# A change to a kernel

A Trainium2 kernel in raw Bass. Each change is traced through the code before it is run; then its result is given, and at the end why.

## The inputs

From the reference program:

~~~python
D_MODEL = 2048
BATCH = 1
SEQ = 256
DEPTH = 1
D_MIX = D_MODEL
D_FOURIER = D_MIX // 2
N_FOURIER_GROUPS = 4
FOURIER_GROUP = D_FOURIER // N_FOURIER_GROUPS
D_MLSTM = D_MIX - D_FOURIER
N_MLSTM_HEADS = 4
HEAD_V = D_MLSTM // N_MLSTM_HEADS
HEAD_QK = HEAD_V // 2
D_QK = N_MLSTM_HEADS * HEAD_QK
N_GATES = 4 * N_MLSTM_HEADS
D_IN = D_FOURIER + 2 * D_QK + 2 * D_MLSTM + N_GATES
CHUNK = 64
D_FF = 5632
CONV_W = 3
N_MOD = 6
EPS = 1e-6
M_INIT = -1e30
SSM_WIDTH = 1024
SSM_GROUP = 16
SSM_GROUPS = SSM_WIDTH // SSM_GROUP
SSM_STATE = 64
DT_MIN = 1e-3
DT_MAX = 1e-1
N_HEADS = 16
N_KV = 4
HEADS_PER_KV = N_HEADS // N_KV
HEAD_DIM = 64
CMP_LEN = 32
CMP_STRIDE = 16
CMP_HID = 256
SEL_BLOCK = 64
N_SEL = 16
WINDOW = 512
Q_BLOCK = 128
SEL_FORCE = 1e4
NEG_INF = -1e30
N_BUCKETS = 32
MAX_DIST = 1024
Q_COLS = N_HEADS * HEAD_DIM
KV_COLS = N_KV * HEAD_DIM
NSA_GATE_COLS = 3 * N_HEADS
IN_COLS = SSM_WIDTH + Q_COLS + 6 * KV_COLS + NSA_GATE_COLS + 2 * D_MODEL
def setup_inputs(seed=0):
    out = dict(first_inputs(seed))
    for name, value in second_inputs(seed + 1).items():
        if name != "x":
            out[name + "_2"] = value
    return out
def setup_inputs(seed=0):
    import zlib
    import numpy as np
    out = dict(_drawn_inputs(seed))
    spreads = {}
    factors = {'norm1_w': 6.776,
     'mlstm_norm_w': 8.0,
     'norm2_w': 7.417,
     'b_conv': 7.484,
     'ssm_a_re_2': 200.0,
     'cmp_pos_2': 6.415,
     'ffn2_post_g_2': 3.473,
     'ssm_a_im_2': 31.44,
     'ssm_log_dt_2': 33.72,
     'ssm_b_re_2': 43.624,
     'ssm_b_im_2': 43.52,
     'ssm_c_re_2': 43.784,
     'ssm_c_im_2': 43.64}
    for name, (base, spread) in spreads.items():
        noise = np.random.default_rng([zlib.crc32(name.encode()), seed]).standard_normal(out[name].shape)
        drawn = base * np.exp(spread * noise) if base else spread * noise
        out[name] = jnp.asarray(drawn.astype(out[name].dtype))
    for name, factor in factors.items():
        out[name] = (out[name] * factor).astype(out[name].dtype)
    return out
~~~

## The kernel

This version passes the check below. Parts that the changes do not touch are left out, as marked.

~~~python
import math
from contextlib import ExitStack
import numpy as np
import concourse.bass as bass
from concourse import mybir
F32 = mybir.dt.float32
F32R = mybir.dt.float32r
ACT = mybir.ActivationFunctionType
ALU = mybir.AluOpType
AX = mybir.AxisListType
ds = bass.ds
P = 128
T = 256
# ... lines 14 to 61 left out
def build(nc, I, out):
    plan = stream_plan()
    ctx = ExitStack()
    def sem(name):
        return ctx.enter_context(nc.semaphore(name))
# ... lines 67 to 69 left out
        at = here[0] if at is None else at
# ... lines 71 to 81 left out
    OV = here[0]
    hid_hi = sb("hid_hi", 24 * T, F32R)
    hid_lo = sb("hid_lo", 24 * T, F32R)
    FN = here[0]
    f_nat = sb("f_nat", MT * D)
    RB = here[0]
    row = sb("row", D)
# ... lines 89 to 95 left out
    TT = here[0]
# ... lines 97 to 137 left out
    pt2 = sb("pt2", 28 * T, at=OV)
# ... lines 139 to 177 left out
    bt = sb("bt", 2 * 512, at=OV + 36864)
    cc = sb("cc", 2 * 4 * P, at=OV + 40960)
    cw = sb("cw", 2 * 512, at=OV + 45056)
    trig = sb("trig", 512, at=FN)
    sine = sb("sine", 2 * 512, at=FN + 2048)
    cosine = sb("cosine", 2 * 512, at=FN + 6144)
    rot_r = sb("rot_r", 512, at=FN + 10240)
    rot_i = sb("rot_i", 512, at=FN + 12288)
    ct = sb("ct", 4 * P, at=FN + 14336)
    backs = sb("backs", 4 * 512, at=RB)
    z_r = sb("z_r", 512, at=TT)
    z_i = sb("z_i", 512, at=TT + 2048)
# ... lines 190 to 193 left out
    ps = ctx.enter_context(nc.psum_tensor("ps", [P, 8 * 512], F32))
# ... lines 195 to 208 left out
    names = """const_in tab_in tab_ready raw_turned cols_made c_in csilu_made mod_made x_in
# ... lines 210 to 222 left out
        cc_made rot_made xs_made sg_in glu_a glu_e glu_r wo_sum wo_hi mixed_made
        """.split()
    S = {n: sem(n) for n in names}
# ... lines 226 to 232 left out
    def bank(b, a=0, n=512, parts=P):
        return ps[0:parts, b * 512 + a:b * 512 + a + n]
    def chunk(t, k, m=None):
        t, at = (t[0], 2 * k * T + t[1]) if isinstance(t, tuple) else (t, k * T)
        return t[:, at:at + T] if m is None else t[:, at + m * P:at + (m + 1) * P]
# ... lines 238 to 297 left out
        def tiles(w, off=0):
# ... lines 299 to 363 left out
    def _(pool):
# ... lines 365 to 415 left out
        def spread_row(src, at=0):
# ... lines 417 to 479 left out
        def spread_b(c):
            if c:
                pool.wait_ge(S["bt_made"], 2 * c)
            for v in range(2):
                for jj in range(4):
                    for g in range(2):
                        at = v * 512 + jj * P + 32 * jj + 16 * g
                        last = pool.tensor_copy(bn[64 * g:64 * g + 64, at:at + 16],
                                                bc[64 * g:64 * g + 64, v * 512 + (4 * c + jj) * 16:v * 512 + (4 * c + jj + 1) * 16])
# ... lines 489 to 492 left out
        for pr in range(16):
# ... lines 494 to 498 left out
            for k, (w, z) in enumerate(((cosine, z_r), (sine, z_i), (cosine, z_i), (sine, z_r))):
# ... lines 500 to 535 left out
    def rows_cols(half, m, n=0, width=HALF, swapped=False):
        at = m * HALF + n * 512
        return ps[:, ds(2048 - half * 2048 + at if swapped else half * 2048 + at, width)]
# ... lines 539 to 543 left out
    def pair_banks(pb, s):
        return ps[:, (pb + 2 * s) * 512:(pb + 2 * s + 2) * 512].rearrange("p (a v t) -> p a v t", v=2, t=T)
# ... lines 546 to 587 left out
        last = chunks - 2
# ... lines 589 to 624 left out
    def gate_rows(pe, n, b, wg):
        for k in range(KC):
            wh, wl = (w[:, k * n:(k + 1) * n] for w in wg)
            pe.matmul(bank(b, 0, T, n), wh, chunk(xt_hi, k), start=k == 0, stop=False)
            pe.matmul(bank(b, 0, T, n), wh, chunk(xt_lo, k), start=False, stop=False)
            last = pe.matmul(bank(b, 0, T, n), wl, chunk(xt_hi, k), start=False, stop=k == KC - 1)
# ... lines 631 to 640 left out
    def _(act):
# ... lines 642 to 691 left out
        def scaled_hi(n, g, gain):
            act.wait_ge(S["norm_turned"], 8 * n + g + 1)
            for k in range(2):
                c = 2 * g + k
                last = act.activation(chunk(xt_hi, c), bank(turn_bank(n, g), k * T, T), ACT.Copy,
# ... lines 697 to 897 left out
        def waves(pr):
# ... lines 899 to 902 left out
            link.then(act.activation(sine[:, at], trig[:, :], ACT.Sin, scale=6.283185))
            link.then(act.activation(trig[:, :], trig[:, :], ACT.Abs))
            act.activation(cosine[:, at], trig[:, :], ACT.Sin, scale=-6.283185,
                           bias=par[:, 16 * ST:16 * ST + 1]).then_inc(S["cos_made"], 1)
        def take_b(pr):
# ... lines 908 to 910 left out
            act.activation(bt[:, pr % 2 * 512:(pr % 2 + 1) * 512], bank(4), ACT.Copy).then_inc(S["bt_copied"], 1)
        def finish_y(c):
# ... lines 913 to 915 left out
            act.activation(chunk(ps_hi, c), v, ACT.Copy).then_inc(S["y_hi"], 1)
        def tile_out(t):
            act.wait_ge(split_used, plan["in2"][1] + t + 3)
            src = bank(TILE_BANK[t % 3], 0, T)
            if t < 28:
                last = act.activation(chunk(pt2, t), src, ACT.Copy, scale=DH ** -0.5 if 8 <= t < 16 else 1.0)
            else:
                if t >= 32:
                    act.wait_ge(sg_sent[t % 4], 16 * ((t - 28) // 4))
                last = act.activation(chunk(sg_out, t % 4), src, ACT.Sigmoid)
            last.then_inc(S["tile_copied"], 1)
        def send_gate(t):
            act.wait_ge(S["tile_copied"], 20 + t + 1)
            act.dma_start(sg_dram[t - 28], chunk(sg_out, t % 4)).then_inc(sg_sent[t % 4], 16)
# ... lines 930 to 1063 left out
    def _(dve):
# ... lines 1065 to 1109 left out
        def scaled_lo(n, g, gain):
            dve.wait_ge(S["norm_hi"], 8 * n + g + 1)
            for k in range(2):
                c = 2 * g + k
                last = dve.scalar_tensor_tensor(out=chunk(xt_lo, c), in0=bank(turn_bank(n, g), k * T, T),
                                                scalar=cols[:, gain + c:gain + c + 1], in1=chunk(xt_hi, c).bitcast(F32),
# ... lines 1116 to 1207 left out
        def ffn(n, boundary, after, scaled=nothing, rs_ready=nothing):
# ... lines 1209 to 1358 left out
        two = lambda a: a.rearrange("h (d t) -> h d t", d=2)
        for u in range(16):
# ... lines 1361 to 1370 left out
            elif u == 6:
                dve.wait_ge(S["gt_made"], 1)
                dve.wait_ge(S["const_in"], 32)
                for k in range(4):
                    last = dve.tensor_scalar(grow[:, k * T:(k + 1) * T], ps[0:4, 2560 + k * T:2560 + (k + 1) * T],
# ... lines 1376 to 1577 left out
                    take_post(e, 0)
                elif u == 14:
                    weigh_post(e, 0, n_rows)
            return after
        ffn(0, enter_ffn0, after_ffn0)
        ffn(1, enter_ffn1, after_post(4, 4, "down11"), scaled_ffn1, take_ffn1)
        pc = lambda i: par[:, i * ST:(i + 1) * ST]
        a_im = cols[:, C_AIM:C_AIM + ST]
        tt = lambda o, a, b, op: dve.tensor_tensor(o, a, b, op)
        def rates():
            link.then(dve.memset(par[:, 16 * ST:16 * ST + 1], math.pi / 2))
            link.then(dve.tensor_scalar(pc(1), cols[:, C_ARE:C_ARE + ST], -1e-4, None, ALU.min))
            dve.wait_ge(S["p_act"], 1)
            dve.tensor_tensor(pc(2), pc(1), pc(0), ALU.mult).then_inc(S["p_dve"], 1)
            tt(pc(8), pc(1), pc(1), ALU.mult)
            tt(pc(9), a_im, a_im, ALU.mult)
            link.then(tt(pc(3), a_im, pc(0), ALU.mult))
            c1 = 6.28125
            c2 = math.floor((TWO_PI - c1) * 2 ** 20) / 2 ** 20
            c3 = TWO_PI - c1 - c2
            tt(pc(8), pc(8), pc(9), ALU.add)
            link.then(dve.tensor_scalar(pc(10), pc(3), 1 / TWO_PI, ROUND, ALU.mult, ALU.add))
            link.then(dve.tensor_scalar(pc(10), pc(10), ROUND, None, ALU.subtract))
            for c in (c1, c2, c3):
                link.then(dve.scalar_tensor_tensor(out=pc(3), in0=pc(10), scalar=-c, in1=pc(3), op0=ALU.mult, op1=ALU.add))
            link.then(dve.tensor_scalar(pc(5), pc(3), 1 / TWO_PI, 0.5, ALU.mult, ALU.min))
            dve.tensor_scalar(pc(5), pc(5), -0.5, None, ALU.max).then_inc(S["p_dve"], 1)
            dve.reciprocal(pc(9), pc(8))
        def drives():
            dve.wait_ge(S["p_act"], 3)
            link.then(dve.tensor_scalar(pc(7), pc(7), -1.0, 1.0, ALU.mult, ALU.add))
            tt(pc(6), pc(6), pc(4), ALU.mult)
            link.then(tt(pc(7), pc(7), pc(4), ALU.mult))
            link.then(dve.tensor_scalar(pc(7), pc(7), -1.0, None, ALU.add))
            tt(pc(10), pc(7), pc(1), ALU.mult)
            tt(pc(11), pc(6), a_im, ALU.mult)
            tt(pc(12), pc(6), pc(1), ALU.mult)
            link.then(tt(pc(13), pc(7), a_im, ALU.mult))
            tt(pc(10), pc(10), pc(11), ALU.add)
            link.then(tt(pc(12), pc(12), pc(13), ALU.subtract))
            tt(pc(14), pc(10), pc(9), ALU.mult)
            link.then(tt(pc(15), pc(12), pc(9), ALU.mult))
        def angle(pr):
            if pr:
                dve.wait_ge(S["cos_made"], pr)
            for e in range(2):
                last = dve.tensor_scalar(trig[:, e * T:(e + 1) * T], trow[:, :],
                                         pc(5)[:, 2 * pr + e:2 * pr + e + 1], ROUND, ALU.mult, ALU.add)
            link.then(last)
            link.then(dve.tensor_scalar(trig[:, :], trig[:, :], ROUND, None, ALU.subtract))
            for e in range(2):
                part = slice(e * T, (e + 1) * T)
                last = dve.scalar_tensor_tensor(out=trig[:, part], in0=trow[:, :],
                                                scalar=pc(5)[:, 2 * pr + e:2 * pr + e + 1],
                                                in1=trig[:, part], op0=ALU.mult, op1=ALU.subtract)
            last.then_inc(S["ang_made"], 1)
        def make_c(c):
            dve.wait_ge(S["cc_made"], c + 1)
            if c:
                dve.wait_ge(S["y_made"], 2 * c)
            cr, ci = bank(5, 0, P), bank(5, P, P)
            f = [pc(14 + v)[:, 4 * c:4 * c + 4].unsqueeze(2).to_broadcast([P, 4, 32]) for v in range(2)]
            b3 = lambda a: a.rearrange("p (j n) -> p j n", n=32)
            t = [ct[:, k * P:(k + 1) * P] for k in range(4)]
            for o, a, b in ((0, cr, 0), (1, ci, 1), (2, cr, 1), (3, ci, 0)):
                last = tt(b3(t[o]), b3(a), f[b], ALU.mult)
            link.then(last)
            tt(t[0], t[0], t[1], ALU.subtract)
            link.then(tt(t[2], t[2], t[3], ALU.add))
            for k, (a, sign) in enumerate(((t[0], 1.0), (t[2], -1.0))):
                for jj in range(4):
                    at = k * 512 + jj * P + jj * 32
                    last = dve.scalar_tensor_tensor(out=cw[:, at:at + 32], in0=a[:, jj * 32:(jj + 1) * 32], scalar=sign,
                                                    in1=cmask[:, :], op0=ALU.mult, op1=ALU.mult)
            last.then_inc(S["cw_made"], 1)
            dve.wait_ge(S["cw_made"], c + 1)
        def turn_in(pr):
            at = slice(pr % 2 * 512, (pr % 2 + 1) * 512)
            dve.wait_ge(S["bu_made"], pr + 1)
            dve.wait_ge(S["cos_made"], pr + 1)
# ... lines 1658 to 1667 stand in the diff
            link.then(tt(rot_i[:, :], rot_i[:, :], z_i[:, :], ALU.subtract))
            for src, dst in ((rot_r, z_r), (rot_i, z_i)):
                for e in range(2):
                    j = 2 * pr + e
                    last = dve.tensor_tensor_scan(dst[:, e * T:(e + 1) * T], pc(4)[:, j:j + 1].to_broadcast([P, T]),
                                                  src[:, e * T:(e + 1) * T], 0.0, ALU.mult, ALU.add)
            last.then_inc(S["scan_made"], 1)
        def sum_y(c):
            dve.wait_ge(S["y_made"], 2 * c + 2)
            if c >= 2:
                dve.wait_ge(S["y_lo"], c - 1)
            dve.scalar_tensor_tensor(out=hval[:, c % 2 * T:(c % 2 + 1) * T], in0=chunk(pt2, c),
                                     scalar=cols[:, C_SD + c:C_SD + c + 1], in1=bank(7, 0, T),
                                     op0=ALU.mult, op1=ALU.add).then_inc(S["y_sum"], 1)
        def rest_y(c):
            dve.wait_ge(S["y_hi"], c + 1)
            rest(chunk(ps_lo, c), hval[:, c % 2 * T:(c % 2 + 1) * T], chunk(ps_hi, c), S["y_lo"])
        def swap_keys(br):
            src = pt2[:, (20 + 4 * br) * T:(22 + 4 * br) * T]
            dve.tensor_copy(swp[0:64, br * 512:(br + 1) * 512], src[64:128, :])
            dve.tensor_copy(swp[64:128, br * 512:(br + 1) * 512], src[0:64, :]).then_inc(S["swapped"], 1)
        def blocks(x):
            raw = (raw_k, raw_v)[x]
            for g in range(NKV):
                src = pt2[g % 2 * 64:g % 2 * 64 + 64, (16 + 2 * x + g // 2) * T:(17 + 2 * x + g // 2) * T]
                tok = src.rearrange("p (i l two) -> p two l i", l=8, two=2)
                pos = pos_t[g % 2 * 64:g % 2 * 64 + 64, :].rearrange("p (l two) -> p two l", two=2)
                for two in range(2):
                    dst = raw[two * 64:two * 64 + 64, :].rearrange("p (l c) -> p l c", c=60)
                    for lh in range(2):
                        last = dve.tensor_tensor(
                            dst[:, 8 * lh:8 * lh + 8, 15 * g:15 * g + 15], tok[:, two, :, lh:lh + 15],
                            pos[:, two, 8 * lh:8 * lh + 8].unsqueeze(2).to_broadcast([64, 8, 15]), ALU.add)
            last.then_inc(S["raw_made"], 1)
        for t in range(60):
            if t == 0:
                split("in2", 0, 0, 0)
                post_tail(4, 4, 0.5, "down11")
                for q in range(4):
                    new_x(4, q)
                dve.sem_inc(S["x_made"], 1)
                split("in2", 0, 0, 1)
                total(5, 2, 2)
                mean_square()
                norm_scale(5)
                for g in range(8):
                    scaled_lo(3, g, C_MP)
            elif t < 28 and t > 1:
                split("in2", 0, 0, t)
            elif t >= 28:
                split("gg", 0, 0, t - 28)
            if t == 0:
                continue
            if t == 1:
                dve.wait_ge(S["wg_split_hi"], 2)
                dve.tensor_tensor(wg2_lo[:, :], wg_raw[:, :], wg2_hi[:, :].bitcast(F32), ALU.subtract).then_inc(S["wg_split"], 1)
            elif t == 3:
                rates()
                dve.wait_ge(S["pos_made"], 1)
                dve.tensor_copy(pos_t[:, :], bank(5, 0, 32)).then_inc(S["pos_copied"], 1)
            elif t == 5:
                drives()
                link.then(dve.memset(cw[:, :], 0.0))
            elif t == 6:
                dve.wait_ge(S["s5_in"], 16 * N_S5)
                angle(0)
                copy_gate_rows(dve, 48, 7, 1)
            elif t == 7:
                angle(1)
            elif t == 57:
                dve.wait_ge(S["tile_copied"], 48)
                dve.wait_ge(S["bn_made"], 8)
                for br in range(2):
                    swap_keys(br)
            for s in range(16):
                at = slot_start(s)
                if t == at + 1:
                    turn_in(s)
                elif t == at + 2:
                    scans(s)
# ... lines 1748 to 1914 left out
    def _(pe):
        pe.sem_inc(split_used, 2)
        def wide_steps(dst, at, ks):
            for k in ks:
                wh, wl = (w[:, at + k * P:at + (k + 1) * P] for w in (w_hi, w_lo))
                if k == KC - 1:
                    pe.matmul(dst[:, T:2 * T], wl, chunk(xt_hi, k), start=False, stop=False)
                    last = pe.matmul(dst, wh, both(k), start=False, stop=True)
                else:
                    pe.matmul(dst, wh, both(k), start=k == 0, stop=False)
                    last = pe.matmul(dst[:, T:2 * T], wl, chunk(xt_hi, k), start=False, stop=False)
# ... lines 1926 to 1929 left out
        def tile_unit(name, per_body, i, u, dst, xh=xt_hi, xl=xt_lo, k0=0, n=KC, w0=0, waits=True, done=True,
# ... lines 1931 to 1934 left out
            for k in range(n):
# ... lines 1936 to 1938 left out
                pe.matmul(dst, wh, chunk(xh, k0 + k), start=start and k == 0, stop=False)
                pe.matmul(dst, wh, chunk(xl, k0 + k), start=False, stop=False)
                last = pe.matmul(dst, wl, chunk(xh, k0 + k), start=False, stop=stop and k == n - 1)
# ... lines 1942 to 1944 left out
        def pair_tile(split_index, tile, dst, xh, xl, b):
            pe.wait_ge(split_made, split_index + 1)
            at = b * UNIT + tile * P
            for k in range(8):
                wh, wl = (w[:, at + k * T:at + k * T + P] for w in (w_hi, w_lo))
                pe.matmul(dst, wh, chunk(xh, k), start=k == 0, stop=False)
                pe.matmul(dst, wh, chunk(xl, k), start=False, stop=False)
                last = pe.matmul(dst, wl, chunk(xh, k), start=False, stop=k == 7)
            if tile:
                last.then_inc(split_used, 1)
        def rows_half(name, per_half, half, u0, split0, xh=xt_hi, xl=xt_lo, swapped=False, hid_base=None,
                      units=None, ready=None, quarters=False, after=nothing):
            for c in units or range(per_half):
# ... lines 1958 to 1963 left out
                if quarters and c == per_half - 1:
                    for n in range(2):
                        for kk in range(2):
                            k, at = 2 * c + kk, u % 2 * UNIT + kk * HALF + n * 512
                            wh, wl = (w[:, at:at + 512] for w in (w_hi, w_lo))
                            for m in range(MT):
                                dst = rows_cols(half, m, n, 512)
                                pe.matmul(dst, chunk(xh, k, m), wh, start=False, stop=False)
                                pe.matmul(dst, chunk(xh, k, m), wl, start=False, stop=False)
                                last = pe.matmul(dst, chunk(xl, k, m), wh, start=False, stop=kk == 1)
                        last.then_inc(split_used if n else S["quarter"], 1)
                    continue
                for kk in range(2):
                    k = 2 * c + kk
                    for m in range(MT):
                        a, b = chunk(xh, k, m), chunk(xl, k, m)
# ... lines 1980 to 2033 left out
        def narrow_part(name, u, dst, ks, norm_index, done=False):
            pe.wait_ge(split_made, plan[name][1] + u + 1)
            for k in ks:
# ... lines 2037 to 2040 left out
                pe.matmul(dst, wh, chunk(xt_hi, k), start=k == 0, stop=False)
                pe.matmul(dst, wh, chunk(xt_lo, k), start=False, stop=False)
                last = pe.matmul(dst, wl, chunk(xt_hi, k), start=False, stop=k == KC - 1)
# ... lines 2044 to 2110 left out
        def weigh_unit(b, weight, unit, start, stop):
            for j in range(4):
                part = unit[j // 2] if isinstance(unit, tuple) else unit[:, j // 2 * HALF:(j // 2 + 1) * HALF]
                last = pe.matmul(ps[32 * j:32 * j + 32, b * 512:(b + 1) * 512], weight.to_broadcast([P, 32]),
# ... lines 2115 to 2169 left out
        for k in range(4):
            for m in range(MT):
                last = pe.transpose(ps[0:4, 2560 + k * T + m * P:2560 + k * T + (m + 1) * P],
# ... lines 2173 to 2198 left out
        def four1(g):
            if g >= 2:
                pe.wait_ge(S["four1_copied"], g - 1)
            for m in range(MT):
                for k in range(2):
                    last = pe.matmul(bank(g % 2, m * T, T), chunk(projt, 2 * g + k, m),
# ... lines 2205 to 2216 left out
                four1(g + 1)
            scale_units((0, 3, 6, 8)[g], (3, 3, 2, 2)[g])
            pe.wait_ge(S["four1_copied"], g + 1)
            for c in range(2):
                for v, (at, n) in enumerate(((0, P + 1), (P + 1, P - 1))):
                    for m in range(MT):
                        a = m * 512 + v * T + c * P
                        last = pe.matmul(bank(4 + g, c * T + at, n), four[:, a:a + P],
                                         dft2[:, m * T + at:m * T + at + n], start=m == 0, stop=m == 1)
            last.then_inc(S["four2"], 1)
            if g == 0:
                turn_sum(3, 0, 0, 4)
        pe.wait_ge(S["mod_made"], 4)
        pe.wait_ge(S["const_in"], 32)
        def scores(h):
            if h:
                pe.wait_ge(S["arg_made"], h)
            pe.matmul(bank(3), sel1[:, h * P:(h + 1) * P], rows1[:, 1024:1536], start=True,
                      stop=True).then_inc(S["bcast_made"], 1)
            for s in range(2):
                last = pe.matmul(bank(4 + h % 2, s * T, T), chunk(projt, 12 + h, s), chunk(projt, 8 + h),
                                 start=True, stop=True)
            last.then_inc(S["score_made"], 1)
        scores(0)
        for h in range(HEADS1):
            if h < HEADS1 - 1:
                scores(h + 1)
                scale_units(10 + 2 * h, 2)
            pe.wait_ge(S["pt_made"], h + 1)
            if h:
                pe.wait_ge(S["num_taken"], h)
            for d in range(2):
                for m in range(MT):
                    keys = [s for s in range(2) if (s <= m if d == 0 else s >= m)]
                    for s in keys:
                        x = 2 * d + s
                        last = pe.matmul(bank(NUM[2 * d + m], 0, 257), pt1[:, x * T + m * P:x * T + (m + 1) * P],
                                         v_one[:, s * 1028 + h * 257:s * 1028 + (h + 1) * 257],
                                         start=s == keys[0], stop=s == keys[-1])
            last.then_inc(S["num_made"], 1)
        turn_sum(2, 0, 1, 5)
        pe.wait_ge(S["mod_made"], 5)
        pe.wait_ge(S["num_taken"], 4)
        at_out1 = plan["out1"][1]
        rows_half("out1", 8, 0, 0, at_out1, units=range(2), ready=S["mix_lo"])
        pe.wait_ge(S["h_done"], 1)
        for g in range(4):
            for k in range(2):
                for m in range(MT):
                    c = 2 * g + k
                    last = pe.transpose(bank(4 + g, k * T + m * P, P),
                                        h_nat[:, m * 1024 + c * P:m * 1024 + (c + 1) * P], ident[:, :])
            last.then_inc(S["ym_turned"], 1)
        rows_half("out1", 8, 0, 0, at_out1, units=range(2, 8), ready=S["mix_lo"])
        rows_half("out1", 8, 1, 8, at_out1 + 8, quarters=True)
        norm(1)
        ffn(0)
        ffn(1)
        norm(3)
        def bring(pr):
            c = pr // 2
            if pr % 2:
                if c:
                    pe.wait_ge(S["cw_made"], c)
                else:
                    pe.wait_ge(S["pos_copied"], 1)
                pe.wait_ge(S["s5_in"], 16 * (N_S5 if c < 4 else N_S5 + 4))
                for v in range(2):
                    at = (v * 4 + c % 4) * P
                    last = pe.transpose(bank(5, v * P, P), cc[:, at:at + P], ident[:, :])
                last.then_inc(S["cc_made"], 1)
            pe.wait_ge(S["bn_made"], c + 1)
            if pr:
                pe.wait_ge(S["bt_copied"], pr)
            for v in range(2):
                for e in range(2):
                    at = v * 512 + (2 * (pr % 2) + e) * P
                    last = pe.transpose(bank(4, (2 * v + e) * P, P), bn[:, at:at + P], ident[:, :])
            last.then_inc(S["bt_made"], 1)
        def drive(pr):
            pe.wait_ge(S["bt_copied"], pr + 1)
            if pr:
# ... lines 2299 to 2306 stand in the diff
            if pr % 2 == 0:
                pe.wait_ge(S["cw_made"], c + 1)
                if c:
                    pe.wait_ge(S["y_sum"], c)
# ... lines 2311 to 2323 stand in the diff
            if t == 0:
                first_two(narrow_part, "in2", [bank(b, 0, T) for b in TILE_BANK[:2]], 3, 4)
            elif t < 28 and t > 1:
                tile_unit("in2", 0, 0, t, bank(TILE_BANK[t % 3], 0, T))
            elif t >= 28:
                tile_unit("gg", 0, 0, t - 28, bank(TILE_BANK[t % 3], 0, T))
            if t == 1:
                pe.wait_ge(S["small_in"], 16 * N_SMALL)
                pe.transpose(bank(5, 0, 32), pos2[:, :], ident[0:32, 0:32]).then_inc(S["pos_made"], 1)
            elif t == 4:
                pe.wait_ge(S["wg_split"], 2)
                gate_rows(pe, 48, 7, (wg2_hi, wg2_lo))
            elif t == 5:
                bring(0)
            elif t == 6:
                bring(1)
            elif t == 7:
                drive(0)
                gate_turn(pe, 48, 7, 1)
            elif t == 58:
                for br in range(2):
                    if br:
                        pe.wait_ge(S["cw_made"], 8)
                    else:
                        pe.wait_ge(S["bt_copied"], 16)
                    for st in range(2):
                        for c in range(2):
                            last = pe.transpose(bank(4 + br, st * T + c * P, P), chunk(pt2, 22 + 4 * br + c, st), ident[:, :])
                    last.then_inc(S["vt_made"], 1)
            for s in range(17):
                at = slot_start(s)
                if t == at and s:
                    read(s - 1)
                elif t == at + 1 and s < 15:
                    drive(s + 1)
                elif t == at + 2 and s < 14:
                    bring(s + 2)
        mix = plan["mix"][1]
        def compress(x):
            pe.wait_ge(S["raw_made"], x + 1)
            pe.wait_ge(S["vn_copied"], x + 1)
            raw = (raw_k, raw_v)[x]
            for u in range(2):
                pe.wait_ge(landed[u], 16 * (plan["mix"][0] // SLOTS + x + 1))
                for k in range(8):
                    kk = 8 * u + k
                    last = pe.matmul(bank(4 + x, 0, T, 60), raw[:, kk * 60:(kk + 1) * 60],
                                     stage[:, u * UNIT + k * T:u * UNIT + (k + 1) * T],
                                     start=kk == 0, stop=kk == 15)
                last.then_inc(direct_used, 1)
        def glu_tile(g, tile):
            if tile == 0:
                if g == 0:
                    pe.wait_ge(S["y_lo"], 8)
                    pe.wait_ge(S["tile_copied"], 80)
                elif g == 1:
                    pe.wait_ge(S["y_sum"], 8)
                else:
                    pe.wait_ge(S["glu_e" if g % 2 else "glu_a"], g // 2)
            pair_tile(mix + g, tile, bank(6 + g % 2, tile * T, T), ps_hi, ps_lo, g % 2)
        def glu(g):
            for tile in range(2):
                glu_tile(g, tile)
        def turn_hidden(x):
            pe.wait_ge(S["hn_gelu"], x + 1)
            for c in range(2):
                last = pe.transpose(bank(x, c * 60, 60), hid_n[:, x * T + c * P:x * T + (c + 1) * P], ident[0:60, 0:60])
            last.then_inc(S["ht_made"], 1)
        compress(0)
        glu(0)
        glu(1)
        compress(1)
        turn_hidden(0)
        glu(2)
        turn_hidden(1)
        glu(3)
        pe.wait_ge(S["ht_copied"], 2)
        for c in range(2):
            pe.matmul(bank(2, 0, 60), w2[:, c * P:(c + 1) * P], hid_t[:, c * 60:(c + 1) * 60], start=c == 0, stop=c == 1)
        for g in range(NKV):
# ... lines 2404 to 2409 left out
        for m in range(MT):
            for h in range(NH):
                half = slice(h % 2 * 64, h % 2 * 64 + 64)
                q = pt2[half, (8 + h // 2) * T + m * P:(8 + h // 2) * T + (m + 1) * P]
# ... lines 2414 to 2444 left out
        def key_tile(br, h):
            g = h // 4
            if g % 2 == h % 2:
                return pt2, 20 + 4 * br + g // 2
# ... lines 2449 to 2451 left out
        for i in range(2 * NH + 2):
            if i < 2 * NH:
# ... lines 2454 to 2460 left out
                for m in range(MT):
                    n = (m + 1) * P
                    last = pe.matmul(bank(i % 2, m * P, n), pt2[half, (8 + h // 2) * T + m * P:(8 + h // 2) * T + (m + 1) * P],
# ... lines 2464 to 2565 left out
    I = {}
    for name, a in arrays.items():
        I[name] = nc.dram_tensor(f"in_{name}", a.shape, mybir.dt.from_np(a.dtype), kind="ExternalInput").ap()
# ... lines 2569 to 2580 left out
~~~

## The check

Each version is built for the chip and then run in the instruction-level simulator with its race detector on. The run must end, and the outputs must be finite and agree with the reference within bounds. A version can fail by a data race, a semaphore race, a deadlock, NaN or inf, wrong values, a read of memory that it has not written, or a refusal by the build. The simulator fills memory that was never written with NaN and refuses most reads of bytes that still belong to an earlier tile.

## Change 1, to the kernel above

~~~diff
--- before.py
+++ after.py
@@ -1658,10 +1658,12 @@
             if pr:
                 dve.wait_ge(S["scan_made"], pr)
                 dve.wait_ge(S["back_made"], pr)
-            tt(rot_r[:, :], bank(2), cosine[:, at], ALU.mult)
-            tt(z_r[:, :], bank(3), sine[:, at], ALU.mult)
-            tt(rot_i[:, :], bank(3), cosine[:, at], ALU.mult)
-            tt(z_i[:, :], bank(2), sine[:, at], ALU.mult).then_inc(S["rot_made"], 1)
+            bu = ps[:, 2 * 512:4 * 512].rearrange("p (e v t) -> p v e t", e=2, v=2)
+            pair = lambda a: a.rearrange("p (e t) -> p e t", e=2)
+            tt(pair(rot_r[:, :]), bu[:, 0], pair(cosine[:, at]), ALU.mult)
+            tt(pair(z_r[:, :]), bu[:, 1], pair(sine[:, at]), ALU.mult)
+            tt(pair(rot_i[:, :]), bu[:, 1], pair(cosine[:, at]), ALU.mult)
+            tt(pair(z_i[:, :]), bu[:, 0], pair(sine[:, at]), ALU.mult).then_inc(S["rot_made"], 1)
         def scans(pr):
             dve.wait_ge(S["rot_made"], pr + 1)
             tt(rot_r[:, :], rot_r[:, :], z_r[:, :], ALU.add)
@@ -2299,8 +2301,10 @@
                 pe.wait_ge(S["rot_made"], pr)
             for v in range(2):
                 for e in range(2):
+                    r = 64 * (pr % 2) + 32 * e
                     at = pr % 2 * 512 + (2 * v + e) * P
-                    last = pe.matmul(bank(2 + v, e * T, T), bt[:, at:at + P], chunk(pt2, pr // 2), start=True, stop=True)
+                    last = pe.matmul(bank(2 + e, v * T, T), bt[r:r + 32, at:at + P], chunk(pt2, pr // 2)[r:r + 32, :],
+                                     start=True, stop=True)
             last.then_inc(S["bu_made"], 1)
         def read(pr):
             c = pr // 2
@@ -2311,13 +2315,13 @@
                 else:
                     pe.wait_ge(S["g_copied"], 2)
             pe.wait_ge(S["xs_made"], pr + 1)
-            for e in range(2):
-                jj = 2 * (pr % 2) + e
-                for k in range(2):
-                    at = k * 512 + jj * P
-                    last = pe.matmul(bank(7, 0, T), cw[:, at:at + P],
+            for k in range(2):
+                for e in range(2):
+                    jj = 2 * (pr % 2) + e
+                    at = k * 512 + jj * P + 32 * jj
+                    last = pe.matmul(ps[32 * jj:32 * jj + 32, 7 * 512:7 * 512 + T], cw[:, at:at + 32],
                                      backs[:, 2 * k * 512 + e * T:2 * k * 512 + (e + 1) * T],
-                                     start=pr % 2 + e + k == 0, stop=pr % 2 + e + k == 3)
+                                     start=k == 0, stop=k == 1)
             last.then_inc(S["y_made"], 1)
         for t in range(60):
             pe.wait_ge(S["tile_copied"], 20 + t - 2)
~~~

### Trace

1. The hunks.
   - `turn_in`: four VectorE products read banks 2 and 3 through `bu`, a 4-D view split as (e v t), instead of whole banks. They write `rot_r`, `z_r`, `rot_i` and `z_i` as (e t) pairs, and `rot_made` still gets 1.
   - `drive`: the contraction shrinks from 128 partitions to 32 starting at `r`, and the output moves from `bank(2 + v, e * T, T)` to `bank(2 + e, v * T, T)`. `bu_made` still gets 1.
   - `read`: loops are swapped to k outer and e inner. The stationary operand becomes 32 columns of `cw`, the output 32 partitions of bank 7, and the flags become `start=k == 0`, `stop=k == 1`. `y_made` still gets 1.

2. Do the 32 rows kept in `drive` hold everything nonzero in `bt`? `spread_b` writes `bn[64 * g:64 * g + 64, at:at + 16]` with `at = v * 512 + jj * P + 32 * jj + 16 * g`. Within block jj, columns 32jj to 32jj+31 are filled by g = 0 and 1. `bring` transposes `bn[:, at:at + P]` at `v * 512 + (2 * (pr % 2) + e) * P`, so jj = 2(pr%2)+e, into bank 4 at (2v+e)·P. Those columns become rows 32jj to 32jj+31.
   - pr=0: e=0 has jj=0, r=0; e=1 has jj=1, r=32.
   - pr=7: jj=2, r=64 and jj=3, r=96.
   - pr=15 repeats 64 and 96.

   In every trip r = 64(pr%2)+32e = 32jj. The dropped rows come from `bn` columns that `spread_b` never writes. They had to be zero for the old full contraction to be right, though the fill itself is in left-out lines. The sum is unchanged.

3. Shapes and legality of the `drive` operands. `bt[r:r + 32, at:at + P]` is 32 by 128, and `at` peaks at 512+384 = 896, ending at 1024, the size of `bt`. The moving side is `chunk(pt2, pr // 2)[r:r + 32, :]`, 32 by 256, on the same start partition. The output is 128 partitions by 256 fp32, half a bank. The Trainium skill's TensorE page admits row tiles starting at 0, 32, 64 and 96, and both SBUF operands agree on theirs. K=32 with M=128 is a row tile over all columns.

4. Could two row tiles now meet in one bank? That page says matmuls on different row groups overlap, and the PSUM page says different row tiles may not be in one bank together. The order for pr=0 is: v0e0, rows 0, bank 2; v0e1, rows 32, bank 3; v1e0, rows 0, bank 2; v1e1, rows 32, bank 3. Each bank sees one row tile per trip, which is what the move from `2 + v` to `2 + e` secures. With the old placement, bank 2 would have taken rows 0 and 32 together. Across trips, bank 2 goes from rows 0 (pr=0) to rows 64 (pr=1). Between them stands `pe.wait_ge(S["rot_made"], pr)`, met only after VectorE has consumed both banks, which itself follows `dve.wait_ge(S["bu_made"], pr + 1)`. No overlap remains.

5. Does v=1 with `start=True` damage v=0 in the same bank? It clears the bits of the 2 KiB bank but not the data. Each product is a single matmul that nothing adds to later, so columns 0 to 255 keep their values. Bits are set again on columns 256 to 511.

6. Does `turn_in` read the new placement? `ps[:, 2 * 512:4 * 512]` is 2048 − 1024 = 1024 columns, so (e=2, v=2, t=256). Element (e, v, t) sits at 1024 + 512e + 256v + t, exactly `bank(2 + e, v * T, T)`. `bu[:, 0]` is [128, 2, 256] with e step 512, the real part; `bu[:, 1]` is the imaginary part.
   - The old code used bank 2 = v0 for `rot_r` and `z_i`, and bank 3 = v1 for `z_r` and `rot_i`. The new lines use 0, 1, 1, 0 in the order rot_r, z_r, rot_i, z_i: the same.
   - `pair(cosine[:, at])` splits 512 into e and t, matching `angle`, which fills `e * T`. `scans` reads `src[:, e * T:(e + 1) * T]`: the same order.
   - Each instruction has one PSUM input and one SBUF input, outputs are SBUF fp32, and all start at partition 0. That satisfies the limit of one PSUM tensor input for VectorE and raises no quadrant mismatch.

7. Bank timing on the VectorE side: each instruction touches both banks 2 and 3 instead of one. PE writes them only in `drive` among the printed lines of this phase, behind `rot_made`. That increment sits on the fourth product. It follows the three others in the strict FIFO, and PE's next write cannot begin before it. The old set of four also covered both banks before the increment. `TILE_BANK` is in left-out lines, but the change claims no new bank.

8. `read`: are the 32 columns the nonzero ones? `make_c` writes `cw[:, at:at + 32]` with `at = k * 512 + jj * P + jj * 32`; the new read uses `k * 512 + jj * P + 32 * jj`. For pr=0: 0 and 160 (k=0), 512 and 672 (k=1). For pr=15: jj=2 gives 320, jj=3 gives 480, then 832 and 992, ending at 1024. The index is identical. Old output column m of block jj was nonzero only for m in 32jj to 32jj+31, so output partitions 32jj to 32jj+31 receive exactly their sum over k and the others received zeros.

9. Accumulation in bank 7. The old flags started once per c and stopped at the end of odd pr. The new order for pr even is k0 jj0 start, k0 jj1 start, k1 jj0 add, k1 jj1 add. Does the second start clear the first group's bits? The Trainium skill's PSUM page gives the zero region as bank × the quadrants written; jj0 writes partitions 0–31 and jj1 writes 32–63, so the groups are independent. For pr odd, quadrants 2 and 3 start afresh and leave 0 and 1 intact. After pr=2c+1 all four quadrants have been overwritten once and added once.

10. Column tiles sharing bank 7: all contract over 128 rows, so there is no row-tile difference, and different column tiles may share a bank on disjoint partitions. M=32 outputs at 32j, including 96, match the column-tile rule; operands start at partition 0. `backs` offsets 2k·512+eT reach 1024+256+256 = 1536, inside 2048, with the same k and e association as before.

11. Consumers of `y_made`. `sum_y` waits for 2c+2 and reads all partitions of `bank(7, 0, T)`. The increment is on k=1, e=1, last in program order, and matmuls complete in that order. The next overwrite, at even pr, waits `pe.wait_ge(S["y_sum"], c)`. For pr=2 that is 1, met after `sum_y(0)`. `make_c(c)` rewrites `cw` after `y_made` 2c, so the narrower reads are covered. Counts for `bu_made`, `rot_made` and `y_made` keep one per trip; no wait changes.

12. Scope: `pair` and `bu` are local to `turn_in`, and `r` is local to `drive`. `bank` has no use for partition offsets, and `read` therefore writes `ps[32 * jj:...]` directly, as `weigh_unit` writes its quadrants. No buffer grows.

13. Weighing. Values, bank placement, flags and waits all agree. The riskiest new access is the pair of concurrent row tiles in `drive`, closed by `bank(2 + e, v * T, T)` together with `pe.wait_ge(S["rot_made"], pr)`. A smaller doubt is the builder's acceptance of fp32 row tiles at partition 96, for which the skill gives support. The forecast is that the version passes.

Verdict before the run: it passes the check (chance of passing: 88 in 100).

### Result

The version passed the check. It also gave the right result on a Trainium2 chip.

## Why change 1 passed

A near version failed with a data race:

~~~text
PsumBankConflict: PSUM bank conflict (core 0): PE WRITE(ps) and the earlier PE WRITE(ps) both use PSUM bank 3, partitions 0-31, and nothing orders them: the earlier instruction is PE instruction #10310 and engine PE is only synchronized with PE instructions through #10206. PSUM collision: two Tensor Engine matmuls from different row tiles (stationary operands at SBUF partitions 32 and 0, tiling mode 32x128) write the same PSUM bank quadrant (partitions 0-127 and 0-127) without ordering. The PE array runs different row tiles of one tiling mode concurrently; on trn2 this is NRT error 1004 (PSUM_COLLISION) at 4 or more fp32 columns per matmul and silently wrong sums at 1-2 columns.
[cut]
~~~

From that version to this one:

~~~diff
--- before.py
+++ after.py
@@ -1659,8 +1659,10 @@
                 dve.wait_ge(S["scan_made"], pr)
                 dve.wait_ge(S["back_made"], pr)
-            tt(rot_r[:, :], bank(2), cosine[:, at], ALU.mult)
-            tt(z_r[:, :], bank(3), sine[:, at], ALU.mult)
-            tt(rot_i[:, :], bank(3), cosine[:, at], ALU.mult)
-            tt(z_i[:, :], bank(2), sine[:, at], ALU.mult).then_inc(S["rot_made"], 1)
+            bu = ps[:, 2 * 512:4 * 512].rearrange("p (e v t) -> p v e t", e=2, v=2)
+            pair = lambda a: a.rearrange("p (e t) -> p e t", e=2)
+            tt(pair(rot_r[:, :]), bu[:, 0], pair(cosine[:, at]), ALU.mult)
+            tt(pair(z_r[:, :]), bu[:, 1], pair(sine[:, at]), ALU.mult)
+            tt(pair(rot_i[:, :]), bu[:, 1], pair(cosine[:, at]), ALU.mult)
+            tt(pair(z_i[:, :]), bu[:, 0], pair(sine[:, at]), ALU.mult).then_inc(S["rot_made"], 1)
         def scans(pr):
             dve.wait_ge(S["rot_made"], pr + 1)
@@ -2298,9 +2300,9 @@
             if pr:
                 pe.wait_ge(S["rot_made"], pr)
-            for d in range(2):
+            for v in range(2):
                 for e in range(2):
-                    v, r = (d + e) % 2, 64 * (pr % 2) + 32 * e
+                    r = 64 * (pr % 2) + 32 * e
                     at = pr % 2 * 512 + (2 * v + e) * P
-                    last = pe.matmul(bank(2 + v, e * T, T), bt[r:r + 32, at:at + P], chunk(pt2, pr // 2)[r:r + 32, :],
+                    last = pe.matmul(bank(2 + e, v * T, T), bt[r:r + 32, at:at + P], chunk(pt2, pr // 2)[r:r + 32, :],
                                      start=True, stop=True)
             last.then_inc(S["bu_made"], 1)
~~~

The place most easily broken is `drive`. Its contraction is now cut to rows `r:r + 32`, so e=0 and e=1 become different row tiles: 0 and 32 for even pr, 64 and 96 for odd pr. The skill's PSUM page says different row tiles must not access one bank at the same time. `bank(2 + e, v * T, T)` keeps each row tile in its own bank within a trip, and `pe.wait_ge(S["rot_made"], pr)` separates trips.

The near version used `v, r = (d + e) % 2, 64 * (pr % 2) + 32 * e` with `bank(2 + v, e * T, T)`. For pr=0 its order was bank 2 row 0, bank 3 row 32, bank 3 row 0, bank 2 row 32. The message names bank 3 with stationary partitions "32 and 0", which fits the middle pair. Alternating v only moved the clash.

`turn_in` follows the layout: `rearrange("p (e v t) -> p v e t", e=2, v=2)` puts element (e, v, t) at 512e + 256v + t from bank 2, exactly where `drive` writes it.

In `read`, all contractions use 128 rows, so no row tiles differ. The outputs lie in separate 32-partition quadrants of bank 7, so `start=k == 0` clears only the bits of its own quadrant, by the PSUM page.

The trace in hindsight. The forecast was right. Step 4 decided it, and the near version's message bears it out: one bank quadrant taking two row tiles of one tiling mode without ordering is refused, one row tile per bank within a trip is not. Steps 5, 6 and 9 close the flags and the layout.

Step 2 rests on left-out lines for the zero fill of `bn`; the pass supports it. Step 7 leaves `TILE_BANK` unseen, and the simulator's race detector reported no conflict there. The doubt in step 13 about row tiles at partition 96 is settled by the build and by the separate chip run with the right result.

To carry over. When a full contraction is cut into row tiles at different start partitions, list bank and row tile for every matmul in issue order: among matmuls of one tiling mode, each bank quadrant must see one row tile until a wait or an explicit drain separates them, and the reader's view must follow any moved output.
